# A change to a kernel

A Trainium2 kernel in raw Bass. Each change is traced through the code before it is run; then its result is given, and at the end why.

## The inputs

From the reference program:

~~~python
D_MODEL = 1024
BATCH = 1
SEQ = 256
DEPTH = 2
HEAD_DIM = 64
N_HEADS = D_MODEL // HEAD_DIM
MOBA_HEADS = N_HEADS // 2
DIL_HEADS = N_HEADS - MOBA_HEADS
MOBA_BLOCK = 256
MOBA_TOPK = 3
MOBA_QCHUNK = 16
DIL_PAIRS = ((128, 1), (512, 4), (2048, 16))
DIL_BLOCK = 128
NSA_HEADS = N_HEADS
NSA_GROUPS = 4
NSA_HPG = NSA_HEADS // NSA_GROUPS
NSA_CMP_LEN = 32
NSA_CMP_STRIDE = 16
NSA_CMP_HIDDEN = 2 * HEAD_DIM
NSA_SEL_BLOCK = 64
NSA_SEL_TOPN = 16
NSA_WINDOW = 512
NSA_WIN_BLOCK = 128
NSA_QCHUNK = 32
NSA_FORCE = 1.0e6
REL_BUCKETS = 32
REL_MAX_DIST = 2048
FFN_HIDDEN = -((-8 * D_MODEL) // (3 * 256)) * 256
PLE_DIM = 256
N_EVEN = (DEPTH + 1) // 2
N_ODD = DEPTH // 2
RMS_EPS = 1e-6
ATTN_SCALE = HEAD_DIM ** -0.5
F32 = jnp.float32
N_HEADS_2 = 8
N_KV_HEADS = 2
ATTN_WIDTH = N_HEADS_2 * HEAD_DIM
KV_WIDTH = N_KV_HEADS * HEAD_DIM
WINDOW = 128
BLOCK = 128
ROPE_DIM = HEAD_DIM // 4
ROPE_THETA = 500000.0
CONV_WIDTH = D_MODEL - ATTN_WIDTH
CONV_K = 3
N_EXPERT_GROUPS = 4
def setup_inputs(seed=0):
    out = dict(first_inputs(seed))
    for name, value in second_inputs(seed + 1).items():
        if name != "x":
            out[name + "_2"] = value
    return out
def setup_inputs(seed=0):
    import zlib
    import numpy as np
    out = dict(_drawn_inputs(seed))
    spreads = {}
    factors = {'norm_mix': 5.418,
     'norm_ffn': 2.821,
     'norm_ple': 8.0,
     'qn_moba': 8.0,
     'kn_moba': 8.0,
     'qn_dil': 8.0,
     'kn_dil': 8.0,
     'qn_nsa': 8.0,
     'kn_cmp': 8.0,
     'kn_slc': 8.0,
     'kn_win': 8.0,
     'cmp_k_pos': 7.999,
     'cmp_k_b1': 8.0,
     'cmp_k_b2': 8.0,
     'cmp_v_b1': 8.0,
     'cmp_v_b2': 5.48,
     'attn_sink_2': 8.0,
     'norm_attn_out_2': 4.325,
     'norm_conv_out_2': 4.967,
     'norm_ffn_2': 3.546,
     'b_router_group_2': 5.258,
     'b_router_expert_2': 4.737,
     'norm_final_2': 2.731}
    for name, (base, spread) in spreads.items():
        noise = np.random.default_rng([zlib.crc32(name.encode()), seed]).standard_normal(out[name].shape)
        drawn = base * np.exp(spread * noise) if base else spread * noise
        out[name] = jnp.asarray(drawn.astype(out[name].dtype))
    for name, factor in factors.items():
        out[name] = (out[name] * factor).astype(out[name].dtype)
    return out
~~~

## The kernel

This version passes the check below. Parts that the changes do not touch are left out, as marked.

~~~python
from contextlib import ExitStack
import concourse.bass as bass
from concourse import mybir
import numpy as np
F32 = mybir.dt.float32
F32R = mybir.dt.float32r
I32 = mybir.dt.int32
ALU = mybir.AluOpType
ACT = mybir.ActivationFunctionType
AX = mybir.AxisListType.X
P = 128
S = 256
# ... lines 13 to 25 left out
NE, NEG = 32, 4
DE = 512
W = 64
NS = 2 * S
NSP = NS + W
# ... lines 31 to 33 left out
JOBS = NE + NS // W
FIXED = 6
# ... lines 36 to 44 left out
C_ID, C_TRI, C_I512, C_I32, C_I4, C_VALID, C_COS, C_SIN, C_SEL, C_W = 0, 128, 256, 768, 800, 804, 805, 821, 837, 897
def view(ap, off, dims):
    return bass.AP(tensor=ap.tensor, offset=ap.offset + off, ap=[list(ap.ap[0])] + [list(d) for d in dims])
def build(nc, A, out):
    ctx = ExitStack()
    with ctx:
# ... lines 51 to 80 left out
        xw = sb("xw", [P, KC, W])
        wr = sb("wr", [P, 2, KC, NEG + NE])
        cst = sb("cst", [P, C_W])
        ones = sb("ones", [P, P])
        mhalf = sb("mhalf", [P, 64])
# ... lines 86 to 102 left out
        tab = sb("tab", [1, 2 * JOBS + 1], I32)
        pb = [ctx.enter_context(nc.psum_tensor(f"pb{i}", [P, 512], F32)) for i in range(8)]
# ... lines 105 to 107 left out
        ident = cst[:, C_ID:C_ID + P]
        tri = cst[:, C_TRI:C_TRI + P]
# ... lines 110 to 216 left out
        pos_ready, tab_done, sel_done = sem("pos_ready"), sem("tab_done"), sem("sel_done")
# ... lines 218 to 225 left out
        job_ready, job_cols = sem("job_ready"), sem("job_cols")
# ... lines 227 to 297 left out
        def at(j, per_job, more):
# ... lines 299 to 301 left out
            return j * per_job + ((FIXED + ahead) * per_job + more)
# ... lines 303 to 310 left out
        def job_home(l, j, q):
            if isinstance(j, int) and j <= FIXED:
# ... lines 313 to 316 left out
                if job < FIXED - 1 or j < FIXED:
# ... lines 318 to 325 left out
        def home_free(j, q):
            if isinstance(j, int) and j <= FIXED:
# ... lines 328 to 436 left out
        def root(key, wait, col, n, width, parts=P):
# ... lines 438 to 481 left out
        def jobs_work():
            return rt[0:NE, 1024:1024 + JOBS], rt[0:NE, 1088:1088 + JOBS], rt[0:NE, 1150:1151]
        block = ctx.enter_context(nc.Block())
        @block.sync
        def _(sp):
# ... lines 487 to 510 left out
            def expert(j):
                return sp.value_load(tab[0:1, bass.ds(j, 1)], min_val=0, max_val=NE - 1)
            for l in range(2):
                seg = 2 * l
                for i in range(len(stream[seg])):
                    if l == 0 and i == 2:
                        load_x(1, x2_loaded)
                    if l == 0 and i == RAW:
                        for dst, src in PARS[1:NPAR0] + [(cst[:, P:], A["consts"][:, P:]), (oneh, A["onehot"]), (tmask, A["row_masks"]), (relb[:], A["rel_bias"])]:
# ... lines 520 to 530 left out
                sp.wait_ge(tab_done, l + 1)
                more = sp.value_load(tab[0:1, 2 * JOBS:2 * JOBS + 1], min_val=NS // W - FIXED - 1, max_val=JOBS - FIXED - 1)
# ... lines 533 to 535 left out
                for j in range(2, FIXED + 1):
# ... lines 537 to 554 left out
        def _(pool):
# ... lines 556 to 564 left out
            nc.gpsimd.memset(mhalf[:], -0.5).then_inc(pch, 1)
            for dst, src in PARS[NPAR0:]:
                nc.gpsimd.dma_start(dst, src).then_inc(par2_loaded, 16)
            for r, (wait, col, n, parts_n, width) in enumerate(ROOTS):
# ... lines 569 to 618 left out
                else:
                    nc.gpsimd.tensor_scalar(a, a, float(width * EPS), None, ALU.add).then_inc(pch, 1)
                pool.wait_ge(pch, r + 3 if last else r + 2)
                nc.gpsimd.tensor_tensor(a, a, mhalf[0:parts_n, 0:n], ALU.pow).then_inc(rstd_done, 1)
        @block.scalar
        def _(act):
            act.dma_start(ident, A["consts"][:, 0:P]).then_inc(cst_loaded, 16)
            act.dma_start(*PARS[0]).then_inc(cst_loaded, 16)
            split = {0: 0, 2: 0}
            def split_to(seg, n):
                while split[seg] < min(n, len(stream[seg])):
# ... lines 630 to 636 left out
                    nc.scalar.activation(parts[:, (SPL0[seg] + k) % SPL, 0, 0:kk * nn], raw[:, place, 0:kk * nn],
                                         ACT.Copy).then_inc(hi_done[seg], 1)
# ... lines 639 to 648 left out
            def evac_half(n, half):
# ... lines 650 to 652 left out
                for c in range(4 * half, 4 * half + 4):
# ... lines 654 to 656 left out
                    nc.scalar.activation(xT[:, 0, c, :], src, ACT.Copy, scale=gT[:, col + c:col + c + 1]).then_inc(xT_a, 1)
# ... lines 658 to 668 left out
            def rows(n, b):
                act.wait_ge(row_ready, ROWS_AT[n] + 1)
                nc.scalar.activation(rrow, b[:, 0:S], ACT.Copy).then_inc(row_done, 1)
                if n >= 6:
                    nc.scalar.activation(rrow2, b[:, 0:S], ACT.Square).then_inc(row_done, 1)
            def evac_proj(layer, hi):
                seg = SEG[layer]
                for g in range(PJ_AT[layer], hi):
# ... lines 677 to 680 left out
                    if n == 48:
                        act.wait_ge(used[seg], pieces[-1][0] + 1)
                        nc.scalar.activation(gate_t, pb[2][0:n, 0:S], ACT.Copy).then_inc(win_a, 1)
# ... lines 684 to 687 left out
                    nc.scalar.activation(d, x, ACT.Copy, scale=rstd(N_PROJ[layer], 0)).then_inc(pj_a, 1)
# ... lines 689 to 704 left out
            def compress_in():
                for b in range(4):
                    act.wait_ge(cT_ready, 1)
                    kv, g = b // 2, 2 * (b % 2)
                    for odd, rows in enumerate((slice(0, HD), slice(HD, P))):
                        nc.scalar.activation(win_part(rows, kv, 0, g), win_rows(pb[4 + b], odd), ACT.Copy).then_inc(cT_rounded, 1)
                nc.scalar.activation(posr[:, :, 0, :], g2T[:, H_POS:HEAD_ROWS].rearrange("p (v l) -> p v l", v=2), ACT.Copy)\
                    .then_inc(cT_rounded, 1)
            def evac_heads(layer):
                for z, (_, dst, gain) in enumerate(QT[layer]):
                    g = QT_AT[layer] + z
                    if z // 2 % 2 == 0:
                        act.wait_ge(qt_ready, g // 2 + 1)
                        src = head_bank(layer, z)[:, S * (z % 2):S * (z % 2 + 1)]
                        if gain is None:
                            i = nc.scalar.activation(dst, src, ACT.Copy)
                        else:
                            i = nc.scalar.activation(dst, src, ACT.Copy, scale=g2T[:, gain:gain + 1])
                        i.then_inc(qt_a, 1)
            def pair_hi(layer, i):
# ... lines 725 to 727 left out
                if layer < 2:
                    nc.scalar.activation(xT[:, 0, c, :], src, ACT.Copy).then_inc(xT_a, 1)
                else:
                    l = layer - 2
                    nc.scalar.activation(asq[:, S * c:S * (c + 1)], src, ACT.Square).then_inc(half_sq, 1)
                    nc.scalar.activation(oT[0][:, c, :], src, ACT.Copy,
                                         scale=gT[:, G_ATT + 4 * l + c:G_ATT + 4 * l + c + 1]).then_inc(xT_a, 1)
            def turned_probs(layer, i):
# ... lines 736 to 739 left out
                if u.quarter is not None:
                    nc.scalar.activation(cmpPT[:, 0:P], pb[2][:, 3 * P:4 * P], ACT.Copy)
                w = 2 * S if u.wide else 3 * P
                nc.scalar.activation(probsT(g, 0, u.wide), pb[2][:, 0:w], ACT.Copy).then_inc(pt_a, 1)
            def exps(layer, i):
                u, g = ST[layer][i], ST_AT[layer] + i
                if u.quarter is not None:
# ... lines 747 to 751 left out
                    for hq in range(4):
                        ins = nc.scalar.activation(cmpV[c % 2][hq][32 * hq:32 * hq + NCMP, :], cmpk[0:NCMP, 1, c, :],
                                                   ACT.Copy)
# ... lines 755 to 791 left out
            def transpose_p(f):
                act.wait_ge(p_ready, f + 1)
                act.wait_ge(used[0], FFW[f][2][-1] + 1)
                nc.scalar.activation(hidT[:, :, 0, :], pb[5][:].rearrange("p (a b) -> p a b", a=2), ACT.Copy)\
# ... lines 796 to 807 left out
                        if t:
                            act.wait_ge(used[0], PLW[f][1][c][1] + 1)
                        else:
                            act.wait_ge(ple_ready, 2 * f + c + 1)
                        r = R_HALF[n - 1] + t
                        nc.scalar.activation(xs[:, t, 512 * c:512 * (c + 1)], pb[2 * c + t][:], ACT.Tanh,
                                             scale=rms[:, r:r + 1]).then_inc(ple_th, 1)
                    if c == 0:
                        split_to(0, NEXT[n][1] + 1)
                        evac_half(n, 0)
                        split_to(0, NEXT[n][1] + 2)
                evac_half(n, 1)
                squares(n)
                split_to(0, NEXT[n][1] + SPL)
            def mixer(l):
                seg = SEG[2 + l]
                evac_proj(2 + l, PJ_AT[2 + l] + 2)
                rows(6 + 2 * l, pb[7])
                split_to(seg, conv_group(l, 3) + 1)
                evac_heads(2 + l)
                def squares_out(half):
                    act.wait_ge(y_done, 2 * l + half + 1)
                    nc.scalar.activation(gcT[:, 512 * half:512 * (half + 1)], yT[:, 512 * half:512 * (half + 1)], ACT.Square)\
                        .then_inc(half_sq, 1)
                k = 2 + l
                split_to(seg, conv_group(l, 4) + 1)
                exps(k, 0)
                split_to(seg, conv_group(l, 5) + 1)
                exps(k, 1)
                split_to(seg, OPW[k][0][0] + 1)
                turned_probs(k, 0)
                exps(k, 2)
                split_to(seg, OPW[k][1][0] + 1)
                exps(k, 3)
                turned_probs(k, 1)
                pair_hi(k, 0)
                turned_probs(k, 2)
                pair_hi(k, 1)
                turned_probs(k, 3)
                pair_hi(k, 2)
                split_to(seg, OPW[k][0][1] + 1)
                squares_out(0)
                pair_hi(k, 3)
                squares_out(1)
            def moe(l):
                seg = 2 * l + 1
                n = 7 + 2 * l
                act.wait_ge(wr_loaded, 96)
                nc.scalar.activation(wrs[:, :, 0, :], wr[:, l, :, :], ACT.Copy).then_inc(wr_rounded, 1)
                turned(n)
                act.wait_ge(rstd_done, ROOT_AT[("norm", n)])
                for t in range(NT):
                    nc.scalar.activation(xsp[:, 0, D * t:D * (t + 1)], h[:, t, :], ACT.Copy, scale=rstd(n, t))\
                        .then_inc(xs_rounded, 1)
                act.wait_ge(rt_x, 2 * l + 1)
# ... lines 863 to 871 stand in the diff
                    if k % 4 == 2:
                        act.wait_ge(xsT_a, 5 * l + (2 if k == 2 else 5))
                        act.wait_ge(xsT_v, 5 * l + (3 if k == 2 else 5))
                        ins = nc.scalar.activation(xw[:, k - 2:k + 2, :], xsT[:, k - 2:k + 2, 0:W], ACT.Copy)
                        ins.then_inc(xsT_a if k == 2 else xw_ready[l], 1)
                def window(j):
                    s0 = act.value_load(tab[0:1, bass.ds(at(j, 1, JOBS), 1)], min_val=0, max_val=NS)
                    act.wait_ge(used[seg], 4 if isinstance(j, int) and j == 1 else at(j, 6, -4))
                    nc.scalar.activation(xw[:], xsT[:, :, bass.ds(s0, W)], ACT.Copy).then_inc(xw_ready[l], 1)
                def products(j, dst, done, bank, q):
                    act.wait_ge(used[seg], at(j, 6, q - 1))
                    nc.scalar.activation(dst, pb[bank][:], ACT.Copy).then_inc(done[l], 1)
                def first_parts(j, back, m, dst):
                    act.wait_ge(gt_ready[l], at(j, 2, m + 1 - 2 * back))
                    nc.scalar.activation(dst.rearrange("p (k s) -> p k s", k=4),
                                         pb[2 + m][:].rearrange("p (k i s) -> p k i s", k=4, i=2)[:, :, 0, :],
                                         ACT.Copy).then_inc(eg_first[l], 1)
                def tanh(j, back):
                    act.wait_ge(g_added[l], at(j, 1, 1 - back))
                    nc.scalar.activation(ea, eg, ACT.Tanh, scale=0.5).then_inc(eth_done[l], 1)
                def results(j, back):
                    act.wait_ge(used[seg], at(j, 6, -2 if back == 2 else 0))
                    for c in range(2):
                        nc.scalar.activation(ys[:, 512 * c:512 * (c + 1)], pb[4 + c][:], ACT.Copy).then_inc(ys_done[l], 1)
                def to_slots(j, back):
                    s0 = act.value_load(tab[0:1, bass.ds(at(j, 1, JOBS - back), 1)], min_val=0, max_val=NS)
                    for b in range(2):
                        act.wait_ge(yt2_ready[l], at(j, 2, b + 1 - 2 * back))
                        nc.scalar.activation(ysT[:, 4 * b:4 * b + 4, bass.ds(s0, W)],
                                             pb[6 + b][:].rearrange("p (k i s) -> p k i s", k=4, i=2)[:, :, 0, :],
                                             ACT.Copy).then_inc(y_first[l], 1)
                def slots(c):
                    for half in range(2):
                        act.wait_ge(yt_ready, 8 * l + 2 * c + half + 1)
                        nc.scalar.activation(y_slots(half)[:, 0, 512 * c:512 * (c + 1)], slot_bank(half, c)[:], ACT.Copy,
                                             scale=gslot[:, c:c + 1]).then_inc(yt_done, 1)
                def step(j, last=False):
                    later = not isinstance(j, int) or j > 1
                    g0, g1, u0, u1 = (q for q, _, _ in gate_up(j))
                    if later or j:
                        window(j)
                    if later:
                        results(j, 2)
                    if last:
                        slots(0)
                    if later or j:
                        first_parts(j, 1, 0, eg)
                        first_parts(j, 1, 1, eu)
                        tanh(j, 1)
                    if later:
                        to_slots(j, 2)
                    products(j, gs, gs_done, 0, g1)
                    products(j, us, us_done, 1, u1)
                for j in range(FIXED):
                    step(j)
# ... lines 927 to 953 left out
            for f in range(2):
# ... lines 955 to 961 left out
                if f == 0:
# ... lines 963 to 968 left out
                    for kv in range(2):
                        act.wait_ge(used[0], CMPW[kv] + 1)
                        nc.scalar.activation(hidw[0:NWIN, kv, :], pb[kv][0:NWIN, 0:2 * P], ACT.Copy).then_inc(win_a, 1)
                        nc.scalar.activation(hidp[:, kv, :], pb[2 + kv][0:2, 0:2 * P], ACT.Copy).then_inc(win_a, 1)
# ... lines 973 to 992 left out
            nc.scalar.activation(xs[:, 1, 512:], hg[1][:, 512:], ACT.Copy, scale=rstd(10, 1)).then_inc(ach, 1)
# ... lines 994 to 996 left out
        def _(pe):
            mm = nc.tensor.matmul
            def setup():
                nc.tensor.transpose(pb[0][:, 0:16], prm[0:16, 0, :], ident[0:16, 0:16]).then_inc(set_ready, 1)
            def setup_rest():
                pe.wait_ge(par_loaded, 16 * (NPAR0 + 3))
                mm(pb[6][0:NH, :], relb[:], oneh, start=True, stop=True).then_inc(set_ready, 1)
                pe.wait_ge(par2_loaded, 16 * (len(PARS) - NPAR0))
                nc.tensor.transpose(pb[7][:, P:P + PRM_ROWS], prm[0:PRM_ROWS, 0, :], ident[0:PRM_ROWS, 0:PRM_ROWS])
                nc.tensor.transpose(pb[7][:, 0:HEAD_ROWS], prm[0:HEAD_ROWS, 1, :], ident[0:HEAD_ROWS, 0:HEAD_ROWS])\
                    .then_inc(set_ready, 1)
            def three(out_ap, x, w, k, kw, xcols, wcols, first, last, flip=False):
                for n, (i, j) in enumerate(((0, 0), (1, 0), (0, 1))):
                    a, b = x[:, i, k, xcols], w[j][:, kw, wcols]
                    ins = mm(out_ap, b if flip else a, a if flip else b, start=first and n == 0, stop=last and n == 2)
                return ins
            def turn_half(n, half):
# ... lines 1014 to 1017 left out
                for c in range(4 * half, 4 * half + 4):
                    b = turn_bank(n, c)
                    for t in range(NT):
                        i = nc.tensor.transpose(b[:, S * (c % 2) + P * t:S * (c % 2) + P * (t + 1)],
                                                h[:, t, P * c:P * (c + 1)], ident)
# ... lines 1023 to 1026 left out
            def rows(n, b):
                pe.wait_ge(diag_done, 2 * ROWS_AT[n] + 2)
                for t in range(NT):
                    ins = mm(b[:, P * t:P * (t + 1)], ones[:], diag[t], start=True, stop=True)
# ... lines 1031 to 1069 left out
            def compress_turn():
                pe.wait_ge(pj_a, PJ_AT[1] + 3)
                pe.wait_ge(pj_v, PJ_AT[1] + 3)
                for kv in range(2):
                    for g in range(NG):
                        b = pb[4 + 2 * kv + g // 2]
                        c0 = 1024 + 256 * kv + HD * g
                        for t in range(NT):
                            ins = nc.tensor.transpose(b[0:HD, S * (g % 2) + P * t:S * (g % 2) + P * (t + 1)],
                                                      qkv_t(t)[:, c0:c0 + HD], ident)
                ins.then_inc(cT_ready, 1)
            def heads(layer, z0=0, z1=16):
                for z, (src, _, _) in list(enumerate(QT[layer]))[z0:z1]:
# ... lines 1083 to 1090 left out
                    for t in range(NT):
                        i = nc.tensor.transpose(b[:, S * (z % 2) + P * t:S * (z % 2) + P * (t + 1)], src[t], ident)
                    if z % 2:
                        i.then_inc(qt_ready, 1)
            def scores(layer, i):
# ... lines 1096 to 1102 left out
                for t in range(NT):
                    for jb in range(2):
                        ins = mm(banks[jb][:, u.c0[t]:u.c0[t] + u.nk[t]], u.q[jb][t], u.k[jb][t], start=True, stop=True)
                        if t and u.quarter is None:
                            ins.then_inc(s_ready, 1)
                if u.quarter is not None:
                    pe.wait_ge(cmpT_done, 1)
                    for t in range(NT):
                        for pr in range(2):
                            ins = mm(banks[t][:, 3 * P + 64 * pr:3 * P + 64 * (pr + 1)],
                                     qk[:, u.pair + pr, P * t:P * (t + 1)], cmpT[:, u.quarter, :], start=True, stop=True)
                        ins.then_inc(s_ready, 1)
            def values(layer, i):
# ... lines 1116 to 1122 left out
                for kb in range(NT):
                    q0 = 0 if kb == 0 or u.wide else P
                    for jb in range(2):
                        ins = mm(o[HD * jb:HD * (jb + 1), q0:S], u.v[jb][kb], pt[jb][:, S * kb:S * kb + S - q0],
                                 start=(u.first and kb == 0), stop=(u.last and kb == 1))
                if layer == 1 and u.first:
                    pe.wait_ge(cv_ready, u.pair // 2 + 1)
                    for jb in range(2):
                        ins = mm(o[HD * jb:HD * (jb + 1), 0:S], cmpV[u.pair // 2 % 2][u.h[jb] % 4], cmpPT,
                                 start=False, stop=False)
                ins.then_inc(pv_done, 1)
            def probs_turned(layer, i):
# ... lines 1135 to 1137 left out
                if u.quarter is not None:
                    pe.wait_ge(cn_done, u.quarter + 1)
                    for t in range(NT):
                        nc.tensor.transpose(pb[2 + t][:, 3 * P:4 * P], cmps[:, P * t:P * (t + 1)], ident)
                for jb in range(2):
                    pe.wait_ge(n_done, 4 * g + 2 * jb + 2)
                    p = probs(g, jb, u.wide)
                    for t in range(NT):
                        for kb in range(u.nk[t] // P):
                            ins = nc.tensor.transpose(pb[2 + jb][:, S * kb + (P * t if kb == 0 or u.wide else 0):][:, 0:P],
                                                      p[:, u.c0[t] + P * kb:u.c0[t] + P * (kb + 1)], ident)
# ... lines 1149 to 1203 left out
            def pair_products(l, kk):
                k, seg = 2 + l, SEG[2 + l]
                pe.wait_ge(xT_v, tp_chunks(M_ATT[k]) + kk + 1)
                for c in range(2):
# ... lines 1208 to 1212 left out
                    for t in range(NT):
                        b = pb[4 + 2 * c + t][:]
                        for n, (i, j) in enumerate(((0, 0), (1, 0), (0, 1))):
                            ins = mm(b, oT[i][:, kk, P * t:P * (t + 1)], w[j][:, kk, :], start=(kk == 0 and n == 0),
# ... lines 1217 to 1260 left out
            def ffn(f, m):
# ... lines 1262 to 1271 left out
                def product(q, j, t, c):
                    w = both(0, down[q - 1])
                    for n, (i, p) in enumerate(((0, 0), (1, 0), (0, 1))):
                        ins = mm(pb[2 * c + t][:], hidT[:, j, i, P * t:P * (t + 1)],
# ... lines 1276 to 1310 left out
            def p_rows(f):
                pe.wait_ge(p_loaded, 16 * (f + 1))
                for k in range(2):
                    for t in range(NT):
                        ins = nc.tensor.transpose(pb[5][:, S * k + P * t:S * k + P * (t + 1)],
                                                  rowsP[:, t, P * k:P * (k + 1)], ident)
                ins.then_inc(p_ready, 1)
            def p_proj(f):
# ... lines 1319 to 1322 left out
                for c in range(2):
                    for t in range(NT):
                        for k in range(2):
                            for n, (i, p) in enumerate(((0, 0), (1, 0), (0, 1))):
                                ins = mm(pb[4 + 2 * c + t][:], hidT[:, k, i, P * t:P * (t + 1)], w[p][:, k, 512 * c:512 * (c + 1)],
# ... lines 1328 to 1344 left out
            def compress():
# ... lines 1346 to 1348 left out
                for kv in range(2):
# ... lines 1350 to 1352 left out
                    for l in range(CMP_LEN // 2):
                        mm(pb[kv][0:NWIN, 0:2 * P], windows[:, kv, l % 8, 2 * NG * (l // 8):2 * NG * (l // 8) + NWIN],
                           w1[:, :, P * l:P * (l + 1)], start=(l == 0), stop=(l == CMP_LEN // 2 - 1))
                    if kv == 0:
                        pe.wait_ge(win_a, 1)
                        for t in range(NT):
                            ins = nc.tensor.transpose(pb[2 + t][:, S:S + 48], gate_t[:, P * t:P * (t + 1)], ident[0:48, 0:48])
# ... lines 1360 to 1362 left out
                    for l in range(CMP_LEN // 2):
                        ins = mm(pb[2 + kv][0:2, 0:2 * P], posr[:, kv, :, l], w1[:, :, P * l:P * (l + 1)],
                                 start=(l == 0), stop=(l == CMP_LEN // 2 - 1))
                    ins.then_inc(used[0], 1)
                for kv in range(2):
                    pe.wait_ge(win_a, 2 * kv + 3)
                    hid = pb[kv][:, 256:256 + NG * NCMP]
                    for i in range(2):
                        mm(hid, hidw[0:NWIN, kv, P * i:P * (i + 1)], cst[0:NWIN, C_SEL:C_SEL + NG * NCMP], start=(i == 0), stop=False)
                    for i in range(2):
                        ins = mm(hid, hidp[:, kv, P * i:P * (i + 1)], ones[0:2, 0:NG * NCMP], start=False, stop=(i == 1))
# ... lines 1374 to 1376 left out
                for kv in range(2):
                    for g in range(NG):
                        ins = mm(pb[2][0:NCMP, 256 * kv + HD * g:256 * kv + HD * (g + 1)],
# ... lines 1380 to 1382 left out
                pe.wait_ge(cmpn_done, 2)
                for g in range(NG):
                    ins = nc.tensor.transpose(pb[3][:, 16 * g:16 * g + NCMP],
                                              cmpd[0:NCMP, g, :, :].rearrange("p a b -> p (a b)"), ident[0:NCMP, 0:NCMP])
                ins.then_inc(cmp_ready, 1)
            def conv(l, i, halves=(0, 1)):
                seg = SEG[2 + l]
                s = conv_group(l, i)
                if 0 in halves:
                    pe.wait_ge(lo_done[seg], s + 1)
                    if i == 1:
                        pe.wait_ge(row_done, 4 + 2 * l)
                    if i >= 2:
                        pe.wait_ge(gb_done, 6 * l + i - 1)
                for q in halves:
                    for k in range(KC):
                        ins = three(pb[6 + i % 2][:, S * q:S * (q + 1)], xT, both(seg, s), k, k, slice(0, S),
                                    slice(P * q, P * (q + 1)), k == 0, k == KC - 1, flip=True)
                if 1 in halves:
                    ins.then_inc(used[seg], 1)
            def token_sums(l):
                pe.wait_ge(quad_done, 4 * (l + 1))
                for j, x in ((0, asq), (2, gcT)):
                    for t in range(NT):
                        ins = mm(pb[2][:, j + t:j + t + 1], x[:, P * t:P * (t + 1)], ones[:, 0:1], start=True, stop=True)
                ins.then_inc(yss_ready, 1)
            def spin(n):
                for _ in range(n):
                    mm(pb[7][:, 0:2 * P], ones[:], cst[:, 0:2 * P], start=True, stop=True)
            def moe(l):
                wait_half(7 + 2 * l)
                pe.wait_ge(wr_ready, l + 1)
                for k0, t in ((0, 0), (0, 1), (4, 0), (4, 1)):
                    if (k0, t) == (0, 1):
                        turn_half(7 + 2 * l, 1)
                    if (k0, t) == (4, 0):
                        spin(2)
                        wait_xT(10 + 3 * l)
                    for k in range(k0, k0 + 4):
                        for i in range(2):
                            ins = mm(pb[t][:, 0:2 * (NEG + NE)], xT[:, i, k, P * t:P * (t + 1)],
                                     wrs[:, k, :, :].rearrange("p i n -> p (i n)"), start=(k == 0 and i == 0),
                                     stop=(k == KC - 1 and i == 1))
                ins.then_inc(rt_ready, 1)
                spin(10)
                a = [asg0[:, NE * (t + 1):NE * (t + 2)] for t in range(NT)]
                pe.wait_ge(as_done, l + 1)
                for t in range(NT):
                    ins = mm(pb[1][0:NE, 0:P], a[t], ones[:], start=(t == 0), stop=(t == 1))
                ins.then_inc(cnt_ready, 1)
                pos = pb[2][:, 0:2 * NE]
                mm(pos, tri, asg0[:, NE:3 * NE], start=True, stop=False)
                mm(pos, ones[:], asg0[:, 0:2 * NE], start=False, stop=False)
                cm, wm = rt[0:NE, 512:640], rt[0:NE, 640:641]
                pe.wait_ge(cnt_done, 2 * l + 1)
# ... lines 1438 to 1452 stand in the diff
                            if group == 0:
                                if i == 0:
                                    pe.wait_ge(sel_done, 4 * l + t + 1)
                                    pe.wait_ge(xs_rounded, 2 * l + t + 1)
                                else:
                                    pe.wait_ge(xsp_ready, 2 * l + t + 1)
                            for k in range(4 * group, 4 * group + 4):
                                ins = mm(gather_bank(k)[:], view(xsp[:, i, :], D * t + 512 * (k // 4) + k % 4, [[4, P]]), sel[:, t, :],
                                         start=(t == 0 and i == 0), stop=(t == 1 and i == 1))
                                if t and i:
                                    ins.then_inc(ga_ready, 1)
                def gates_turned():
                    pe.wait_ge(sel_done, 4 * l + 4)
                    for c in range(4):
                        b = pb[2 + c // 2]
                        for t in range(NT):
                            ins = nc.tensor.transpose(b[:, S * (c % 2) + P * t:S * (c % 2) + P * (t + 1)],
                                                      sel[:, t, P * c:P * (c + 1)].bitcast(F32), ident)
                        if c % 2:
                            ins.then_inc(gct_ready, 1)
                    for c in range(4):
                        for t in range(NT):
                            ins = mm(pb[7][:, c:c + 1], gsel[:, t, P * c:P * (c + 1)], ones[:, 0:1], start=(t == 0), stop=(t == 1))
                    ins.then_inc(gct_ready, 1)
                seg = 2 * l + 1
                more = pe.value_load(tab[0:1, 2 * JOBS:2 * JOBS + 1], min_val=NS // W - FIXED - 1, max_val=JOBS - FIXED - 1)
                def landed(j, q, shape):
                    home, there, count = job_home(l, j, q)
                    pe.wait_ge(there, count)
                    return home.rearrange("p (k n) -> p k n", k=shape[0])
                def products(j, q, m, hf, done=1):
                    w = landed(j, q, SHAPES[m])
                    for k in range(4):
                        rows = slice(W * (k % 2), W * (k % 2 + 1))
                        ins = mm(pb[m][rows, :], xw[:, 4 * hf + k, :], w[:, k, :], start=(hf == 0 and k < 2),
                                 stop=(hf == 1 and k >= 2))
                    if done:
                        ins.then_inc(used[seg], done)
                def turn(j, back, m, src, done):
                    pe.wait_ge(done[l], at(j, 1, 1 - back))
                    for q in range(4):
                        ins = nc.tensor.transpose(pb[2 + m][:, P * q:P * (q + 1)],
                                                  view(src, 256 * (q // 2) + q % 2, [[2, P]]), ident)
                    ins.then_inc(gt_ready[l], 1)
                def results(j, back):
                    pe.wait_ge(yadd_done[l], at(j, 2, 1 - 2 * back))
                    for b in range(2):
                        pe.wait_ge(ys_done[l], at(j, 2, b + 1 - 2 * back))
                        for q in range(4):
                            ins = nc.tensor.transpose(pb[6 + b][:, P * q:P * (q + 1)], ys[:, 512 * b + P * q:512 * b + P * (q + 1)],
                                                      ident)
                        ins.then_inc(yt2_ready[l], 1)
                def down(j, back, q0, halves=range(2)):
                    pe.wait_ge(eh_done[l], at(j, 1, 1 - back))
                    for hf in halves:
                        w = landed(j, q0 + hf, SHAPES[2])
                        for c in range(2):
                            for k in range(2):
                                ins = mm(pb[4 + c][W * k:W * (k + 1), :], ehj[:, 2 * hf + k, :],
                                         w[:, k, 512 * c:512 * (c + 1)], start=(hf == 0), stop=(hf == 1))
                        ins.then_inc(used[seg], 1)
                def slots_turned(c):
                    for half in range(2):
                        for kk in range(4):
                            ins = nc.tensor.transpose(slot_bank(half, c)[:, P * kk:P * (kk + 1)],
                                                      ysT[:, 4 * half + kk, P * c:P * (c + 1)], ident)
                        ins.then_inc(yt_ready, 1)
                def step(j, last=False):
                    later = not isinstance(j, int) or j > 1
                    halves = gate_up(j)
                    if last:
                        pe.wait_ge(yadd_done[l], at(j, 2, -3))
                        slots_turned(0)
                    pe.wait_ge(xw_ready[l], at(j, 1, 1))
                    turn(j, 1, 0, gs, gs_done)
                    products(j, *halves[0])
                    turn(j, 1, 1, us, us_done)
                    products(j, *halves[1])
                    if last:
                        pe.wait_ge(yt_v, 8 * l + 2)
                    if later:
                        results(j, 2)
                    products(j, *halves[2])
# ... lines 1536 to 1549 left out
                for j in range(1, FIXED):
# ... lines 1551 to 1562 left out
                def into_tokens(half, t, sc):
                    pe.wait_ge(yt_v, 8 * l + max(2 * sc + half + 1, 6))
                    for i in range(2):
                        ins = mm(pb[2 * half + t][:], selT[:, sc, P * t:P * (t + 1)],
# ... lines 1567 to 1614 left out
        def _(dve):
            v = nc.vector
            chain = [0]
            def link(ins):
                chain[0] += 1
                ins.then_inc(dch, 1)
                dve.wait_ge(dch, chain[0])
            def root_wait(key):
                dve.wait_ge(rstd_done, ROOT_AT[key])
            link(v.memset(ones[:], 1.0))
# ... lines 1625 to 1655 left out
            def rows(n):
                root_wait(("norm", n))
                for t in range(NT):
                    v.tensor_scalar(diag[t], ident, rstd(n, t), None, ALU.mult).then_inc(diag_done, 1)
# ... lines 1660 to 1919 left out
            def nsa_gates():
# ... lines 1921 to 1923 left out
                link(v.tensor_scalar(g0, g0, cst[:, C_VALID:C_VALID + 1], None, ALU.mult))
            def rope(l):
# ... lines 1926 to 1928 left out
                cos, sin = (cst[:, c:c + 16] for c in (C_COS, C_SIN))
# ... lines 1930 to 2023 left out
            def residual2(l):
# ... lines 2025 to 2030 left out
                link(v.tensor_scalar(r, r, float(CW ** 0.5), None, ALU.mult))
# ... lines 2032 to 2057 left out
            def route(l):
# ... lines 2059 to 2073 left out
                i4, i32 = cst[:, C_I4:C_I4 + 4], cst[:, C_I32:C_I32 + NE]
# ... lines 2075 to 2079 left out
                    for t in range(NT):
                        ins = v.scalar_tensor_tensor(lg[:, t, :], pb[t][:, 36 * i:36 * (i + 1)], rstd(7 + 2 * l, t),
                                                     other[:, t, :], ALU.mult, ALU.add)
                    link(ins)
                gl = lg[:, :, 0:NEG]
                link(v.tensor_reduce(gmax, gl, AX, ALU.max))
                link(v.tensor_tensor(gcmp, gl, spread(gmax, 4), ALU.is_lt))
                link(v.scalar_tensor_tensor(gcmp, gcmp, 1.0e6, view(i4, 0, [[0, NT], [1, 4]]), ALU.mult, ALU.add))
                link(v.tensor_reduce(gidx, gcmp, AX, ALU.min))
                link(v.tensor_tensor(goh, view(i4, 0, [[0, NT], [1, 4]]), spread(gidx, 4), ALU.is_equal))
                v.tensor_tensor(gx, gl, spread(gmax, 4), ALU.subtract).then_inc(rt_x, 1)
                e8 = view(rt, 128, [[NE, NT], [8, 4], [1, 8]])
                link(v.tensor_tensor(e8, view(rt, NEG, [[36, NT], [8, 4], [1, 8]]), view(rt, 96, [[4, NT], [1, 4], [0, 8]]), ALU.mult))
                link(v.tensor_scalar(gcmp, goh, -1.0, BIG, ALU.add, ALU.mult))
                link(v.tensor_tensor(e8, e8, view(rt, 80, [[4, NT], [1, 4], [0, 8]]), ALU.add))
                for k in range(2):
                    link(v.tensor_reduce(mx[k], elm, AX, ALU.max))
                    link(v.tensor_tensor(ecmp, elm, spread(mx[k], NE), ALU.is_lt))
                    link(v.scalar_tensor_tensor(ecmp, ecmp, 1.0e6, view(i32, 0, [[0, NT], [1, NE]]), ALU.mult, ALU.add))
                    link(v.tensor_reduce(idx[k], ecmp, AX, ALU.min))
                    link(v.tensor_tensor(oh[k], view(i32, 0, [[0, NT], [1, NE]]), spread(idx[k], NE), ALU.is_equal))
                    if k == 0:
                        link(v.scalar_tensor_tensor(elm, oh[0], -BIG, elm, ALU.mult, ALU.add))
                v.tensor_tensor(asg, oh[0], oh[1], ALU.add).then_inc(as_done, 1)
                v.tensor_tensor(dz, mx[1], mx[0], ALU.subtract).then_inc(rt_x, 1)
                low_tokens(l, 0)
                dve.wait_ge(cnt_ready, l + 1)
                cm, wm = rt[0:NE, 512:640], rt[0:NE, 640:641]
                v.tensor_copy(cm, pb[1][0:NE, 0:P]).then_inc(cnt_done, 1)
                dve.wait_ge(cnt_done, 2 * l + 1)
                link(v.scalar_tensor_tensor(wm, cm[:, 0:1], 0.0, ident[0:NE, 0:1], ALU.is_gt, ALU.max))
                for i in range(1, S // W):
                    ins = v.scalar_tensor_tensor(wm, cm[:, 0:1], float(i * W), wm, ALU.is_gt, ALU.add)
                    if i < S // W - 1:
                        link(ins)
                ins.then_inc(cnt_done, 1)
                dve.wait_ge(rt_e, 2 * l + 2)
                link(v.tensor_reduce(gsum, gx, AX, ALU.add))
                g1, g2 = rt[:, 1904:1906], rt[:, 1906:1908]
                link(v.tensor_scalar(g1, dz, 1.0, None, ALU.add))
                link(v.tensor_tensor(g1, g1, gsum, ALU.mult))
                link(v.reciprocal(g1, g1))
                link(v.tensor_tensor(g2, dz, g1, ALU.mult))
                dve.wait_ge(pos_ready, l + 1)
                ja, jo, jv = jobs_work()
                c3 = rt[0:NE, 1152:1155]
                ij = cst[0:NE, C_I512:C_I512 + JOBS]
                link(v.tensor_copy(c3, pb[3][0:NE, 0:3]))
                v.scalar_tensor_tensor(jv, c3[:, 1:2], float(-W), c3[:, 0:1], ALU.mult, ALU.add)
                link(v.tensor_scalar(ja, ij, c3[:, 2:3], None, ALU.is_ge))
                v.scalar_tensor_tensor(jo, ij, c3[:, 1:2], ja, ALU.is_ge, ALU.subtract).then_inc(job_cols, 1)
                slots, prod = rt[:, 1900:1904], rt[:, 1536:1536 + 4 * NE]
                link(v.tensor_tensor(prod.rearrange("p (k m) -> p k m", k=2), ohs.rearrange("p (k m) -> p k m", k=2),
                                     view(pb[2][:, :], 0, [[0, 2], [1, 2 * NE]]), ALU.mult))
                link(v.tensor_reduce(slots, prod.rearrange("p (k n) -> p k n", n=NE), AX, ALU.add))
# ... lines 2135 to 2146 stand in the diff
                low_tokens(l, 1)
                def gate_rows(t):
                    link(v.tensor_scalar(gsel[:, t, :], i512, sl[0][:, t:t + 1], g1[:, t:t + 1], ALU.is_equal, ALU.mult))
                    link(v.tensor_scalar(gtmp, i512, sl[1][:, t:t + 1], g2[:, t:t + 1], ALU.is_equal, ALU.mult))
                    v.tensor_tensor(gsel[:, t, :], gsel[:, t, :], gtmp, ALU.add).then_inc(sel_done, 1)
                    dve.wait_ge(sel_done, 4 * l + 3 + t)
                return gate_rows
            def moe(l):
                seg = 2 * l + 1
                gate_rows = route(l)
                for k in range(1, KC, 2):
                    dve.wait_ge(ga_ready, KC * l + k + 1)
                    v.tensor_scalar(xsT[:, k, 0:NS], gather_bank(k)[:], gperm[:, l, k:k + 1], None, ALU.mult)\
# ... lines 2160 to 2165 stand in the diff
                dve.wait_ge(xsT_v, 5 * (l + 1))
                def sums(j, back):
                    for m, dst in enumerate((eg, eu)):
                        dve.wait_ge(eg_first[l], at(j, 2, m + 1 - 2 * back))
                        d = dst.rearrange("p (k s) -> p k s", k=4)
                        v.tensor_tensor(d, d, pb[2 + m][:].rearrange("p (k i s) -> p k i s", k=4, i=2)[:, :, 1, :], ALU.add)\
                            .then_inc(g_added[l] if m == 0 else ech[l], 1)
                def hidden(j, back, free=None):
                    dve.wait_ge(eth_done[l], at(j, 1, 1 - back))
                    v.scalar_tensor_tensor(ea, ea, 1.0, eg, ALU.add, ALU.mult).then_inc(ech[l], 1)
                    dve.wait_ge(ech[l], at(j, 2, 2 - 2 * back))
                    if free is not None:
                        dve.wait_ge(used[seg], free)
                    v.scalar_tensor_tensor(eh, ea, 0.5, eu, ALU.mult, ALU.mult).then_inc(eh_done[l], 1)
                def to_slots(j, back):
                    s0 = dve.value_load(tab[0:1, bass.ds(at(j, 1, JOBS - back), 1)], min_val=0, max_val=NS)
                    for b in range(2):
                        dve.wait_ge(y_first[l], at(j, 2, b + 1 - 2 * back))
                        d = ysT[:, 4 * b:4 * b + 4, bass.ds(s0, W)]
                        v.tensor_tensor(d, d, pb[6 + b][:].rearrange("p (k i s) -> p k i s", k=4, i=2)[:, :, 1, :], ALU.add)\
                            .then_inc(yadd_done[l], 1)
                def combine():
                    for c in range(2):
                        dve.wait_ge(gct_ready, 3 * l + c + 1)
                        v.tensor_copy(selT[:, 2 * c:2 * c + 2, :], pb[2 + c][:].rearrange("p (a b) -> p a b", a=2))\
                            .then_inc(gct_done, 1)
                    dve.wait_ge(gct_ready, 3 * l + 3)
                    v.tensor_copy(gslot, pb[7][:, 0:4]).then_inc(gct_done, 1)
                def low_slots(c):
                    for half in range(2):
                        dve.wait_ge(yt_done, 8 * l + 2 * c + half + 1)
                        hi, lo = (y_slots(half)[:, n, 512 * c:512 * (c + 1)] for n in range(2))
                        v.scalar_tensor_tensor(lo, slot_bank(half, c)[:], gslot[:, c:c + 1], hi.bitcast(F32), ALU.mult, ALU.subtract)\
                            .then_inc(yt_v, 1)
                def step(j, last=False):
                    later = not isinstance(j, int) or j > 1
                    if last:
                        low_slots(0)
                    if later or j:
                        sums(j, 1)
                        hidden(j, 1)
                    else:
                        combine()
                    if later:
                        to_slots(j, 2)
                for j in range(FIXED):
                    step(j)
                with dve.Fori(0, more) as j:
                    step(j)
                step(more, last=True)
                end = (more, 1)
                low_slots(1)
                sums(end, 1)
                hidden(end, 1, at(more, 6, 4))
# ... lines 2220 to 2278 left out
def shape_constants():
    c = np.zeros((P, C_W), np.float32)
    c[:, C_ID:C_ID + P] = np.eye(P)
    c[:, C_TRI:C_TRI + P] = np.triu(np.ones((P, P)), 1)
    c[:, C_I512:C_I512 + NS] = np.arange(NS)
# ... lines 2284 to 2329 left out
~~~

## The check

Each version is built for the chip and then run in the instruction-level simulator with its race detector on. The run must end, and the outputs must be finite and agree with the reference within bounds. A version can fail by a data race, a semaphore race, a deadlock, NaN or inf, wrong values, a read of memory that it has not written, or a refusal by the build. The simulator fills memory that was never written with NaN and refuses most reads of bytes that still belong to an earlier tile.

## Change 1, to the kernel above

~~~diff
--- before.py
+++ after.py
@@ -863,9 +863,12 @@
                 nc.scalar.activation(rt[:, 112:120], rt[:, 112:120], ACT.Exp).then_inc(rt_e, 1)
                 act.wait_ge(rt_x, 2 * l + 2)
                 nc.scalar.activation(rt[:, 364:366], rt[:, 364:366], ACT.Exp).then_inc(rt_e, 1)
+                act.wait_ge(job_ready, l + 1)
+                nc.scalar.activation(tab[0:1, :], pb[3][0:1, 0:2 * JOBS + 1], ACT.Copy).then_inc(tab_done, 1)
                 for k in range(0, KC, 2):
                     act.wait_ge(ga_ready, KC * l + k + 1)
                     if k == 4:
+                        act.wait_ge(tab_done, l + 1)
                         more = act.value_load(tab[0:1, 2 * JOBS:2 * JOBS + 1], min_val=NS // W - FIXED - 1, max_val=JOBS - FIXED - 1)
                     nc.scalar.activation(xsT[:, k, 0:NS], gather_bank(k)[:], ACT.Copy,
                                          scale=gperm[:, l, k:k + 1]).then_inc(xsT_a, 1)
@@ -1438,15 +1441,20 @@
                 mm(pos, cm, view(tri[0:NE, :], 0, [[0, 2], [1, NE]]), start=False, stop=True)
                 mm(pb[3][0:NE, 0:1], tri[0:NE, 0:NE], cm[:, 0:1], start=True, stop=True)
                 pe.wait_ge(cnt_done, 2 * l + 2)
-                mm(pb[3][0:1, 128:129], wm, ones[0:NE, 0:1], start=True, stop=True)
                 mm(pb[3][0:NE, 1:2], tri[0:NE, 0:NE], wm, start=True, stop=True)
                 mm(pb[3][0:NE, 2:3], tri[0:NE, 0:NE], wm, start=True, stop=False)
-                mm(pb[3][0:NE, 2:3], ident[0:NE, 0:NE], wm, start=False, stop=True).then_inc(pos_ready, 1)
+                mm(pb[3][0:NE, 2:3], ident[0:NE, 0:NE], wm, start=False, stop=True)
+                ij = cst[0:1, C_I512:C_I512 + JOBS]
+                left = pb[3][0:1, 2 * JOBS:2 * JOBS + 1]
+                mm(left, wm, ones[0:NE, 0:1], start=True, stop=False)
+                mm(left, cst[0:1, C_I512 + 2 * (FIXED + 1):C_I512 + 2 * (FIXED + 1) + 1], mhalf[0:1, 0:1], start=False, stop=True)
+                mm(pb[3][0:1, JOBS:2 * JOBS], cst[0:1, C_I512 + W:C_I512 + W + 1], ij, start=True, stop=False).then_inc(pos_ready, 1)
                 pe.wait_ge(job_cols, l + 1)
                 ja, jo, jv = jobs_work()
-                mm(pb[3][0:1, 0:JOBS], ones[0:NE, 0:1], ja, start=True, stop=True)
-                mm(pb[3][0:1, 64:64 + JOBS], jv, jo, start=True, stop=True).then_inc(job_ready, 1)
+                mm(pb[3][0:1, JOBS:2 * JOBS], jv, jo, start=False, stop=True)
+                mm(pb[3][0:1, 0:JOBS], ones[0:NE, 0:1], ja, start=True, stop=True).then_inc(job_ready, 1)
                 spin(3)
+                pe.wait_ge(tab_done, l + 1)
                 for group in range(2):
                     for t in range(NT):
                         for i in range(2):
@@ -2135,12 +2143,6 @@
                 sl = [slots[:, 0:2], slots[:, 2:4]]
                 i512 = cst[:, C_I512:C_I512 + NS]
                 for t in range(NT):
-                    if t:
-                        dve.wait_ge(job_ready, l + 1)
-                        link(v.tensor_scalar(tab[0:1, 0:JOBS], pb[3][0:1, 0:JOBS], float(NE - 1), None, ALU.min))
-                        link(v.scalar_tensor_tensor(tab[0:1, JOBS:2 * JOBS], cst[0:1, C_I512:C_I512 + JOBS], float(W),
-                                                    pb[3][0:1, 64:64 + JOBS], ALU.mult, ALU.add))
-                        v.tensor_scalar(tab[0:1, 2 * JOBS:2 * JOBS + 1], pb[3][0:1, 128:129], -1.0 - FIXED, None, ALU.add).then_inc(tab_done, 1)
                     link(v.tensor_scalar(sel[:, t, :], i512, sl[0][:, t:t + 1], None, ALU.is_equal))
                     v.scalar_tensor_tensor(sel[:, t, :], i512, sl[1][:, t:t + 1], sel[:, t, :].bitcast(F32), ALU.is_equal, ALU.add)\
                         .then_inc(sel_done, 1)
@@ -2160,6 +2162,7 @@
                         .then_inc(xsT_v, 1)
                     if k % 4 == 3:
                         gate_rows(k // 4)
+                dve.wait_ge(tab_done, l + 1)
                 more = dve.value_load(tab[0:1, 2 * JOBS:2 * JOBS + 1], min_val=NS // W - FIXED - 1, max_val=JOBS - FIXED - 1)
                 dve.sem_inc(yadd_done[l], 1)
                 dve.wait_ge(xsT_a, 5 * (l + 1))
~~~

### Trace

1. The diff, hunk by hunk.
- ACT, route section: adds `wait_ge(job_ready, l + 1)` and one Copy of `pb[3][0:1, 0:81]` into `tab[0:1, :]` (int32), incrementing `tab_done`. It also adds a `tab_done` wait before the k == 4 `value_load`.
- PE, `moe`: the wm·ones product moves from column 128 to column 80 and gains a K=1 product with `mhalf`. Columns 40:80 get an open group whose first product carries `pos_ready`. After `job_cols` that group is closed, then columns 0:40 are written with `job_ready`. A `tab_done` wait is added after `spin(3)`.
- DVE, `route`: removes the `job_ready` wait and the three writes of `tab`, the clamp to NE-1 among them.
- DVE, `moe`: adds a `tab_done` wait before `value_load`.

2. Numbers. NS = 512, W = 64, JOBS = 32 + 8 = 40, FIXED = 6, and `tab` is [1, 81]. The Copy covers 0:81. Writers are 0:40 (ja sum), 40:80 (offsets) and 80 (`left`). All 81 columns are written, with no gap.

3. Value of column 80. The old code gave sum(wm) - 1 - 6. The new code adds `cst[0, C_I512 + 14]` times `mhalf`. `c[:, C_I512:C_I512 + NS] = np.arange(NS)` gives 14, and 14 · -0.5 = -7. The values are equal.

4. Value of columns 40:80. The old code gave 64·j + pb[3][64 + j]. The new first product is `cst[0, C_I512 + 64]` = 64 times ij = 0..39, then jv·jo is added with `start=False`. For j = 0 it is 0 + jv·jo; for j = 20, 1280 + jv·jo; for j = 39, 2496 + jv·jo. These are the same sums of small integers, held in fp32 operands and accumulated in fp32. The int32 output therefore receives whole numbers, as it did from the DVE.

5. Do the written bits survive? The Trainium skill's PSUM page says a `start` product clears the bits of the whole bank on the quadrants it touches, leaving the data. Order in pb[3]: column 0, column 1, column 2 (two products, closed), `left` (start, then accumulate, closed), 40:80 (start). After that, no `start` goes to pb[3] before the accumulate on 40:80; only then does 0:40 start. Had 0:40 come first, the bits of 40:80 would have been cleared, but the new order avoids this. `spin` writes only pb[7]. Columns 0:2 and 80 keep their data through later clears.

6. Does 0:40 overwrite c3's source too early? DVE copies `pb[3][0:NE, 0:3]` after `pos_ready` with `link`, and increments `job_cols` later. PE waits for `job_cols` before either later product. `pos_ready` is now on the last pb[3] product before that wait, and matmuls complete in order, so PE cannot be writing the bank during the DVE read. The group at 40:80 is open during that read, but the bytes read are in finished columns, and the skill allows a synchronised read even of a partial sum.

7. The dropped clamp. For j at or past the total number of jobs, all 32 ja rows are 1 and `tab[j]` becomes 32, above `max_val=NE - 1` in `expert`. Who reads it? The total is at least 8, since 512 slots are filled in pieces of at most 64, and at most 39. With more = total - 7, steps 0..5, the loop and `step(more)` end at job total - 1. SP's printed static range is 2..6, below 8. For j < total at least one expert's inclusive end exceeds j, so the sum is at most 31. The body of SP's dynamic loop is left out; the count of `more` trips after job 6 ends exactly at total - 1. The clamp mattered only for unused entries on what is printed.

8. Window offsets. For j past the total, jo is zero and the offset is 64·j, as before, and those entries are not loaded by `window` or `to_slots`.

9. ACT's place in the chain. ACT runs exp (`rt_e` reaches 2l + 2), then waits for `job_ready`. DVE waits for `rt_e, 2 * l + 2` before `pos_ready` and `job_cols`; PE then gives `job_ready`. ACT has issued everything DVE needs by then. `xs_rounded` comes earlier in ACT's order as well. PE's new `tab_done` wait needs only ACT's Copy. DVE meanwhile produces sel without waiting for PE. No cycle forms.

10. Bank pb[3] after the table. The Copy reads it on ACT. PE's next writes, whether the gathers (`gather_bank` is left out) or `gates_turned` on pb[2] and pb[3], come after `pe.wait_ge(tab_done, l + 1)`. DVE's reads of pb[3] ended before `job_cols`. There is no collision between engines.

11. What went with DVE's removed `job_ready` wait? It also told DVE that PE had finished with ja, jo and jv in `rt`. After it, DVE writes `sel[:, 1, :]`, then `low_tokens(l, 1)`, whose body is left out. The call's textual place follows the sel loop, so it did formerly come after `job_ready`. Could it overwrite rt 1024..1150? `low_tokens(l, 0)` is called while the routing values and logits in `rt` are alive, and PE consumes its product as `xsp[:, 1]` via `xsp_ready`; nothing printed puts `rt` scratch there. `gate_rows`, with its `gtmp`, comes after `ga_ready`, which PE raises after the job products. The allocations of `sel` and `gtmp` are left out.

12. Reads of `tab`. ACT waits for `tab_done` before its load at k == 4. PE waits before the gathers, hence before `more`. DVE has the new wait, and SP keeps its own. Each level is l + 1, with one increment per layer. `tab_done` has a single incrementer, ACT.

13. Layer 1 overwriting layer 0's `tab`. ACT's Copy waits for `job_ready` = 2, behind PE's layer 0 loads and behind DVE's through `job_cols`. ACT's own loads precede it on its queue. SP's loads precede DMAs that PE's `landed` waited for.

14. New operands. `mhalf[0:1, 0:1]` is written by Pool's memset with `pch`; Pool's first root waits for `pch` ≥ 2, and `rstd_done` follows it, on which this PE section depends through ACT and DVE. `cst` beyond column 128 is the load counted in `par_loaded, 16 * (NPAR0 + 3)`, which PE awaited. K=1 products with both operands on partition 0 and fp32 output are legal. ScalarE may read PSUM, and the output is SBUF.

15. Weighing. No printed line shows a fault. The riskiest new access is the accumulation onto 40:80 across the `job_cols` wait, closed by placing `mm(pb[3][0:1, JOBS:2 * JOBS], jv, jo, start=False, ...)` before the 0:40 start. What is left are the unseen `low_tokens` scratch and the unclamped tail in SP's hidden loop. The forecast is a pass.

Verdict before the run: it passes the check (chance of passing: 84 in 100).

### Result

The version passed the check. It also gave the right result on a Trainium2 chip.

## Why change 1 passed

A near version failed with a data race:

~~~text
PsumBankConflict: PSUM bank conflict (core 0): PE WRITE(pb3) and the earlier Activation READ(pb3) both use PSUM bank 3, partitions 0-31, and nothing orders them: the earlier instruction is Activation instruction #501 and engine PE is only synchronized with Activation instructions through #500.
Prior Instruction I-2258 : ACT Activation wait:S[job_ready]>=1 out=[dt.int32@tab_set:[[81, 1], [1, 81]]] in=[dt.float32@pb3_set:[[512, 1], [1, 81]], 0, 1, 0] func=ActivationFunctionType.Copy  update:S[tab_done]++1
[cut]
~~~

From that version to this one:

~~~diff
--- before.py
+++ after.py
@@ -1455,4 +1455,5 @@
                 mm(pb[3][0:1, 0:JOBS], ones[0:NE, 0:1], ja, start=True, stop=True).then_inc(job_ready, 1)
                 spin(3)
+                pe.wait_ge(tab_done, l + 1)
                 for group in range(2):
                     for t in range(NT):
@@ -1483,5 +1484,4 @@
                     ins.then_inc(gct_ready, 1)
                 seg = 2 * l + 1
-                pe.wait_ge(tab_done, l + 1)
                 more = pe.value_load(tab[0:1, 2 * JOBS:2 * JOBS + 1], min_val=NS // W - FIXED - 1, max_val=JOBS - FIXED - 1)
                 def landed(j, q, shape):
~~~

The easiest place to break was bank 3 once ACT became the reader of the job table. The Copy reads `pb[3][0:1, 0:2 * JOBS + 1]` after `job_ready`. PE only runs `spin(3)` on `pb[7]` before the gather products, whose `gather_bank(k)` definition is left out.

The added `pe.wait_ge(tab_done, l + 1)` ahead of `for group in range(2)` makes PE wait for that Copy. The near version had this wait only before `more = pe.value_load(...)`, after the gathers. Its message names Activation I-2258, the Copy, reading pb3, with a PE write that nothing orders. The PE instruction is not printed, so it is likely a gather product. PE was synchronized only through Activation #500, and the Copy is #501.

The rule comes from the message, and the Trainium skill's PSUM page agrees: two engines may not use one bank and quadrant unordered, whichever columns they touch.

Before the change DVE read the bank. In PE's t = 1 gathers, the wait on `sel_done, 4 * l + t + 1` followed those reads in DVE order. That wait says nothing about ACT's Copy.

The accumulation also holds. The product onto `JOBS:2 * JOBS` with `start=False` precedes the `start=True` on `0:JOBS`, which would have cleared its written bits.

The trace in hindsight. The forecast was right. Step 10 decided it: it put every later PE write to `pb[3]` behind `pe.wait_ge(tab_done, l + 1)`, exactly the line that the near version lacked at that place. Step 5 closed the written-bits order.

No step of it fails. Recounted: the table has 2 · 40 + 1 = 81 columns, matching the message's `[1, 81]`; 14 · -0.5 = -7; the job total lies between 8 and 39.

Steps 7, 11 and 13 rested partly on left-out lines: SP's dynamic loop, the body of `low_tokens`, and SP's loads. The pass settles these for the checked inputs, and the chip run gave the right result. A table entry of 32 being loaded is excluded only by the job count.

To carry over. When a read of a PSUM bank moves to another engine, find the next write to that bank by the matmul engine and check that a wait on the new reader's completion comes before it; a wait placed only before the use of the copied data can be too late.
